# Start-up phase of the first feed-forward block: chunking of the modulation, token and weight loads, their prefetch order, and scheduling priorities

A Trainium2 kernel in Tile, reviewed for correctness before it was run.

## The reference

~~~python
import jax, jax.numpy as jnp
from jax import lax
import numpy as np
D_MODEL = 1024
BATCH = 1
SEQ = 256
DEPTH = 2
GRID_W = 64
CTX_LEN = 256
N_MIXERS = 3
D_FF = 2816
N_MOD = 9
ALPHA = (2 * DEPTH) ** 0.25
BETA = (8 * DEPTH) ** -0.25
LN_EPS = 1e-5
ML_INNER = 2 * D_MODEL
ML_HEADS = 4
ML_HEAD_DIM = ML_INNER // ML_HEADS
ML_QKV_BLOCK = 4
ML_CHUNK = 64
ML_CONV = 3
AT_HEADS = 16
AT_KV_HEADS = 4
AT_HEAD_DIM = 64
AT_WINDOW = 128
AT_BLOCK = 128
AT_SIDE_BLOCKS = -(-AT_WINDOW // AT_BLOCK)
ROPE_BASE = 10000.0
SC_WIDTH = 3
N_A = (DEPTH + 2) // N_MIXERS
N_B = (DEPTH + 1) // N_MIXERS
N_C = DEPTH // N_MIXERS
kernel_name = 'hybrid_mlstm_swa_shortconv_flow_backbone'
def layer_norm(x, g, b):
    xf = x.astype(jnp.float32)
    mu = xf.mean(-1, keepdims=True)
    var = jnp.mean(jnp.square(xf - mu), -1, keepdims=True)
    return ((xf - mu) * lax.rsqrt(var + LN_EPS) * g.astype(jnp.float32) + b.astype(jnp.float32)).astype(x.dtype)
def modulate(s, m, slot):
    return s * (1 + m[..., 3 * slot + 1, :]) + m[..., 3 * slot, :]
def gate_of(m, slot):
    return m[..., 3 * slot + 2, :]
def residual_post_norm(s, y, gate, weight, g, b):
    return layer_norm(ALPHA * s + weight * gate * y, g, b)
def swiglu(u, w_in, w_out):
    g, v = jnp.split(u @ w_in, 2, axis=-1)
    return (jax.nn.silu(g) * v) @ w_out
def dwconv_centred(u, w):
    K, C = w.shape
    return lax.conv_general_dilated(u, w[:, None, :], window_strides=(1,), padding=[(K // 2, K // 2)],
                                    dimension_numbers=('NWC', 'WIO', 'NWC'), feature_group_count=C)
def blockdiag(u, w):
    nblk, bs, _ = w.shape
    return jnp.einsum('blnc,ncd->blnd', u.reshape(u.shape[:2] + (nblk, bs)), w).reshape(u.shape)
def axial_rope(n_tokens, head_dim):
    rows_n = n_tokens // GRID_W
    rows = jnp.repeat(jnp.arange(rows_n), GRID_W).astype(jnp.float32)
    cols = jnp.tile(jnp.arange(GRID_W), rows_n).astype(jnp.float32)
    axis_dim = head_dim // 2
    freqs = ROPE_BASE ** (-jnp.arange(0, axis_dim, 2, dtype=jnp.float32) / axis_dim)
    ang = jnp.concatenate([rows[:, None] * freqs, cols[:, None] * freqs], axis=-1)
    return jnp.cos(ang), jnp.sin(ang)
def apply_rope(x, cos, sin):
    xf = x.astype(jnp.float32).reshape(x.shape[:-1] + (-1, 2))
    x1, x2 = xf[..., 0], xf[..., 1]
    return jnp.stack([x1 * cos - x2 * sin, x1 * sin + x2 * cos], axis=-1).reshape(x.shape).astype(x.dtype)
def sink_attend(q, k, v, mask, sink):
    G, R = q.shape[2], q.shape[3]
    s = jnp.einsum('bqgrd,bkgd->bgrqk', q, k).astype(jnp.float32)
    if mask is not None:
        s = jnp.where(mask, s, -jnp.inf)
    sk = sink.astype(jnp.float32).reshape(1, G, R, 1, 1)
    mx = jnp.maximum(s.max(-1, keepdims=True), sk)
    p = jnp.exp(s - mx)
    den = p.sum(-1, keepdims=True) + jnp.exp(sk - mx)
    return jnp.einsum('bgrqk,bkgd->bqgrd', (p / den).astype(v.dtype), v)
def window_attention(ul, uc, w_qkv, sink, w_o, ctx_out):
    B, S, _ = ul.shape
    Lc = uc.shape[1]
    H, G, d = AT_HEADS, AT_KV_HEADS, AT_HEAD_DIM
    R = H // G
    P = AT_SIDE_BLOCKS * AT_BLOCK
    nb = S // AT_BLOCK
    KW = (2 * AT_SIDE_BLOCKS + 1) * AT_BLOCK
    def proj(u):
        L = u.shape[1]
        q, k, v = jnp.split(u @ w_qkv, [H * d, (H + G) * d], axis=-1)
        return q.reshape(B, L, G, R, d) * d ** -0.5, k.reshape(B, L, G, d), v.reshape(B, L, G, d)
    ql, kl, vl = proj(ul)
    qc, kc, vc = proj(uc)
    cos, sin = axial_rope(S, d)
    ql = apply_rope(ql, cos[:, None, None], sin[:, None, None])
    kl = apply_rope(kl, cos[:, None], sin[:, None])
    def band(a):
        ab = jnp.pad(a, ((0, 0), (P, P), (0, 0), (0, 0))).reshape(B, nb + 2 * AT_SIDE_BLOCKS, AT_BLOCK, G, d)
        win = jnp.concatenate([ab[:, o:o + nb] for o in range(2 * AT_SIDE_BLOCKS + 1)], axis=2)
        return jnp.moveaxis(win, 1, 0)
    qb = jnp.moveaxis(ql.reshape(B, nb, AT_BLOCK, G, R, d), 1, 0)
    q_pos = jnp.arange(nb)[:, None] * AT_BLOCK + jnp.arange(AT_BLOCK)
    k_pos = jnp.arange(nb)[:, None] * AT_BLOCK - P + jnp.arange(KW)
    valid = ((jnp.abs(q_pos[:, :, None] - k_pos[:, None, :]) <= AT_WINDOW)
             & (k_pos >= 0)[:, None, :] & (k_pos < S)[:, None, :])
    mask = jnp.concatenate([valid, jnp.ones((nb, AT_BLOCK, Lc), dtype=bool)], axis=-1)
    def attend_block(args):
        q, kw, vw, m = args
        return sink_attend(q, jnp.concatenate([kw, kc], axis=1), jnp.concatenate([vw, vc], axis=1), m, sink)
    ol = lax.map(attend_block, (qb, band(kl), band(vl), mask))
    yl = jnp.moveaxis(ol, 0, 1).reshape(B, S, H * d) @ w_o
    yc = sink_attend(qc, kc, vc, None, sink).reshape(B, Lc, H * d) @ w_o if ctx_out else None
    return yl, yc
def mlstm_chunked(q, k, v, ig, fg, state):
    B, H, L, dh = q.shape
    T = ML_CHUNK
    nc = L // T
    k = k * dh ** -0.5
    chunk = lambda a: jnp.moveaxis(a.reshape((B, H, nc, T) + a.shape[3:]), 2, 0)
    logf = jax.nn.log_sigmoid(fg)
    causal = jnp.tril(jnp.ones((T, T), dtype=bool))
    def step(carry, inp):
        C, n, m = carry
        qc, kc, vc, ic, lf = inp
        b = jnp.cumsum(lf, axis=-1)
        g = b[..., -1]
        d_intra = jnp.where(causal, b[..., :, None] - b[..., None, :] + ic[..., None, :], -jnp.inf)
        d_inter = b + m[..., None]
        m_t = jnp.maximum(d_inter, d_intra.max(-1))
        w_intra = jnp.einsum('bhtd,bhsd->bhts', qc, kc) * jnp.exp(d_intra - m_t[..., None])
        w_inter = jnp.exp(d_inter - m_t)
        num = jnp.einsum('bhts,bhse->bhte', w_intra, vc) + w_inter[..., None] * jnp.einsum('bhtd,bhde->bhte', qc, C)
        den = w_intra.sum(-1) + w_inter * jnp.einsum('bhtd,bhd->bht', qc, n)
        h = num / jnp.maximum(jnp.abs(den), jnp.exp(-m_t))[..., None]
        a = g[..., None] - b + ic
        m_new = jnp.maximum(g + m, a.max(-1))
        w_s = jnp.exp(a - m_new[..., None])
        decay = jnp.exp(g + m - m_new)
        C = decay[..., None, None] * C + jnp.einsum('bhsd,bhse->bhde', kc * w_s[..., None], vc)
        n = decay[..., None] * n + jnp.einsum('bhs,bhsd->bhd', w_s, kc)
        return (C, n, m_new), h
    state, hs = lax.scan(step, state, (chunk(q), chunk(k), chunk(v), chunk(ig), chunk(logf)))
    return state, jnp.moveaxis(hs, 0, 2).reshape(B, H, L, dh)
def mlstm_mixer(ul, uc, w_up, conv_w, conv_b, w_qkv, w_if, b_if, skip, norm_g, w_down, ctx_out):
    E, H, dh = ML_INNER, ML_HEADS, ML_HEAD_DIM
    B = ul.shape[0]
    def prep(u):
        L = u.shape[1]
        xm, z = jnp.split(u @ w_up, 2, axis=-1)
        xc = jax.nn.silu(dwconv_centred(xm, conv_w) + conv_b)
        q, k, v = blockdiag(xc, w_qkv[0]), blockdiag(xc, w_qkv[1]), blockdiag(xm, w_qkv[2])
        gates = (jnp.einsum('ble,xeg->xbgl', q, w_if[:, :E]) + jnp.einsum('ble,xeg->xbgl', k, w_if[:, E:2 * E])
                 + jnp.einsum('ble,xeg->xbgl', v, w_if[:, 2 * E:])).astype(jnp.float32) \
            + b_if.astype(jnp.float32)[:, None, :, None]
        heads = lambda a: a.reshape(B, L, H, dh).transpose(0, 2, 1, 3).astype(jnp.float32)
        return xc, z, heads(q), heads(k), heads(v), gates
    p_c, p_l = prep(uc), prep(ul)
    zero = (jnp.zeros((B, H, dh, dh), jnp.float32), jnp.zeros((B, H, dh), jnp.float32), jnp.zeros((B, H), jnp.float32))
    def scan_dir(p, direction, state):
        q, k, v, gates = p[2:]
        ig, fg = gates[direction, :, :H], gates[direction, :, H:]
        if direction == 1:
            q, k, v, ig, fg = [jnp.flip(a, axis=2) for a in (q, k, v, ig, fg)]
        state, h = mlstm_chunked(q, k, v, ig, fg, state)
        return state, (jnp.flip(h, axis=2) if direction == 1 else h)
    st_f, hc_f = scan_dir(p_c, 0, zero)
    st_b, hc_b = scan_dir(p_c, 1, zero)
    _, hl_f = scan_dir(p_l, 0, st_f)
    _, hl_b = scan_dir(p_l, 1, st_b)
    def finish(p, h):
        xc, z = p[0], p[1]
        L = xc.shape[1]
        h = jax.nn.sigmoid(z.astype(jnp.float32)).reshape(B, L, H, dh) * h.transpose(0, 2, 1, 3)
        mu = h.mean(-1, keepdims=True)
        var = jnp.mean(jnp.square(h - mu), -1, keepdims=True)
        h = ((h - mu) * lax.rsqrt(var + LN_EPS) * norm_g.astype(jnp.float32).reshape(H, dh)).reshape(B, L, E)
        return (h.astype(xc.dtype) + skip * xc) @ w_down
    return finish(p_l, hl_f + hl_b), (finish(p_c, hc_f + hc_b) if ctx_out else None)
def short_conv_mixer(u, w_in, conv_w, w_out):
    bg, cg, xt = jnp.split(u @ w_in, 3, axis=-1)
    return (bg * dwconv_centred(cg * xt, conv_w)) @ w_out
def setup_inputs(seed: int = 0) -> dict:
    key = jax.random.key(seed)
    ks = jax.random.split(key, 26)
    f32 = jnp.float32
    nrm = lambda k, shape, s: jax.random.normal(k, shape, f32) * s
    D, E, H, F = D_MODEL, ML_INNER, ML_HEADS, D_FF
    at_cols = (AT_HEADS + 2 * AT_KV_HEADS) * AT_HEAD_DIM
    ml_b_if = jnp.concatenate([nrm(ks[15], (N_A, 2, H), 0.1),
                               jnp.linspace(3.0, 6.0, H, dtype=f32) + nrm(ks[16], (N_A, 2, H), 0.1)], axis=-1)
    return {
        'x': nrm(ks[0], (BATCH, SEQ, D), 1.0),
        'c': nrm(ks[1], (BATCH, D), 1.0),
        'ctx': nrm(ks[2], (BATCH, CTX_LEN, D), 1.0),
        'c_ctx': nrm(ks[3], (D,), 1.0),
        'mod_w': nrm(ks[4], (DEPTH, D, N_MOD * D), 0.5 * D ** -0.5),
        'mod_b': nrm(ks[5], (DEPTH, N_MOD * D), 0.02),
        'ln_g': 1.0 + nrm(ks[6], (DEPTH, 3, D), 0.02),
        'ln_b': nrm(ks[7], (DEPTH, 3, D), 0.02),
        'ffn_w_in': nrm(ks[8], (DEPTH, 2, D, 2 * F), D ** -0.5),
        'ffn_w_out': nrm(ks[9], (DEPTH, 2, F, D), BETA * F ** -0.5),
        'ml_w_up': nrm(ks[10], (N_A, D, 2 * E), D ** -0.5),
        'ml_conv_w': nrm(ks[11], (N_A, ML_CONV, E), ML_CONV ** -0.5),
        'ml_conv_b': nrm(ks[12], (N_A, E), 0.02),
        'ml_w_qkv': nrm(ks[13], (N_A, 3, E // ML_QKV_BLOCK, ML_QKV_BLOCK, ML_QKV_BLOCK), ML_QKV_BLOCK ** -0.5),
        'ml_w_if': nrm(ks[14], (N_A, 2, 3 * E, 2 * H), 0.1 * (3 * E) ** -0.5),
        'ml_b_if': ml_b_if,
        'ml_skip': 1.0 + nrm(ks[17], (N_A, E), 0.02),
        'ml_norm_g': 1.0 + nrm(ks[18], (N_A, E), 0.02),
        'ml_w_down': nrm(ks[19], (N_A, E, D), BETA * E ** -0.5),
        'at_w_qkv': nrm(ks[20], (N_B, D, at_cols), D ** -0.5),
        'at_sink': nrm(ks[21], (N_B, AT_HEADS), 0.5),
        'at_w_o': nrm(ks[22], (N_B, AT_HEADS * AT_HEAD_DIM, D), BETA * (AT_HEADS * AT_HEAD_DIM) ** -0.5),
        'sc_w_in': nrm(ks[23], (N_C, D, 3 * D), D ** -0.5),
        'sc_conv_w': nrm(ks[24], (N_C, SC_WIDTH, D), SC_WIDTH ** -0.5),
        'sc_w_out': nrm(ks[25], (N_C, D, D), BETA * D ** -0.5),
    }
def reference(x, c, ctx, c_ctx, mod_w, mod_b, ln_g, ln_b, ffn_w_in, ffn_w_out,
              ml_w_up, ml_conv_w, ml_conv_b, ml_w_qkv, ml_w_if, ml_b_if, ml_skip, ml_norm_g, ml_w_down,
              at_w_qkv, at_sink, at_w_o, sc_w_in, sc_conv_w, sc_w_out):
    B = x.shape[0]
    lat_cond = jax.nn.silu(c)
    ctx_cond = jax.nn.silu(c_ctx)
    h, hc = x, ctx
    for i in range(DEPTH):
        kind, j, last = i % N_MIXERS, i // N_MIXERS, i == DEPTH - 1
        m_l = (lat_cond @ mod_w[i] + mod_b[i]).reshape(B, 1, N_MOD, D_MODEL)
        m_c = (ctx_cond @ mod_w[i] + mod_b[i]).reshape(N_MOD, D_MODEL)
        h = residual_post_norm(h, swiglu(modulate(h, m_l, 0), ffn_w_in[i, 0], ffn_w_out[i, 0]),
                               gate_of(m_l, 0), 0.5, ln_g[i, 0], ln_b[i, 0])
        hc = residual_post_norm(hc, swiglu(modulate(hc, m_c, 0), ffn_w_in[i, 0], ffn_w_out[i, 0]),
                                gate_of(m_c, 0), 0.5, ln_g[i, 0], ln_b[i, 0])
        ul, uc = modulate(h, m_l, 1), modulate(hc, m_c, 1)
        if kind == 0:
            yl, yc = mlstm_mixer(ul, uc, ml_w_up[j], ml_conv_w[j], ml_conv_b[j], ml_w_qkv[j], ml_w_if[j],
                                 ml_b_if[j], ml_skip[j], ml_norm_g[j], ml_w_down[j], not last)
        elif kind == 1:
            yl, yc = window_attention(ul, uc, at_w_qkv[j], at_sink[j], at_w_o[j], not last)
        else:
            yl = short_conv_mixer(ul, sc_w_in[j], sc_conv_w[j], sc_w_out[j])
            yc = None if last else short_conv_mixer(uc, sc_w_in[j], sc_conv_w[j], sc_w_out[j])
        h = residual_post_norm(h, yl, gate_of(m_l, 1), 1.0, ln_g[i, 1], ln_b[i, 1])
        h = residual_post_norm(h, swiglu(modulate(h, m_l, 2), ffn_w_in[i, 1], ffn_w_out[i, 1]),
                               gate_of(m_l, 2), 0.5, ln_g[i, 2], ln_b[i, 2])
        if not last:
            hc = residual_post_norm(hc, yc, gate_of(m_c, 1), 1.0, ln_g[i, 1], ln_b[i, 1])
            hc = residual_post_norm(hc, swiglu(modulate(hc, m_c, 2), ffn_w_in[i, 1], ffn_w_out[i, 1]),
                                    gate_of(m_c, 2), 0.5, ln_g[i, 2], ln_b[i, 2])
    return h
_drawn_inputs = setup_inputs
def setup_inputs(seed=0):
    import zlib
    import numpy as np
    out = dict(_drawn_inputs(seed))
    spreads = {}
    factors = {'mod_b': 3.791,
     'ml_conv_b': 7.44,
     'ml_w_if': 8.0,
     'ml_skip': 54.704,
     'ml_norm_g': 35.645,
     'at_sink': 64.0}
    for name, (base, spread) in spreads.items():
        noise = np.random.default_rng([zlib.crc32(name.encode()), seed]).standard_normal(out[name].shape)
        drawn = base * np.exp(spread * noise) if base else spread * noise
        out[name] = __import__('jax').numpy.asarray(drawn.astype(out[name].dtype))
    for name, factor in factors.items():
        out[name] = (out[name] * factor).astype(out[name].dtype)
    return out
~~~

## The kernel before

This version passed the check below.

Parts that the change does not touch are left out, as marked.

~~~python
from contextlib import ExitStack
import numpy as np
import concourse.bass as bass
import concourse.tile as tile
from concourse import mybir
F32 = mybir.dt.float32
F32R = mybir.dt.float32r
BF16 = mybir.dt.bfloat16
I32 = mybir.dt.int32
U32 = mybir.dt.uint32
AF = mybir.ActivationFunctionType
ALU = mybir.AluOpType
AX = mybir.AxisListType
PSUM = bass.MemoryType.PSUM
D = 1024
F = 2816
KD = D // 128
ALPHA = 2.0 ** 0.5
EPS = 1e-5
C0, C1, ALL = slice(0, 256), slice(256, 512), slice(0, 512)
BIG = 1e30
N_ACT, N_W, N_RAW, N_MRAW, W_CAP = 56, 22, 3, 3, 20
MLP, ZP, ATP, HNP, VP = (2,), (1, 3), (2,), (1,), (1, 3)
LAT = (1700, 3500, 3000, 2000, 2200)
SOLO, RY, ST, LT = 2000, 14000, 2500, 1500
WY, HY, HT, MN, XM = 5000, 8000, 10000, 2, 4
ML, MY, MZ, MW, MG, CALM, CM = 2000, 1500, 3000, 2000, (0, 4000), 10000, 80000
HOLD, WARM = 6, (4, 3)
TURN = 5500
# ... lines 30 to 32 left out
class Slots:
    def __init__(s, pool, n, cols, tag):
        s.pool, s.cols, s.tag, s.free, s.held = pool, cols, tag, list(range(n)), {}
    def take(s, dt=F32, name="t"):
        assert s.free, ("no slot", name, sorted(n for n, _ in s.held.values()))
        i = s.free.pop(0)
        t = s.pool.tile([128, s.cols], dt, tag=f"{s.tag}{i}", name=name)
        s.held[t.tensor.name] = name, i
        return t
    def give(s, *tiles):
        for t in tiles:
            if isinstance(t, (list, tuple)):
# ... lines 45 to 47 left out
class Norm:
    def __init__(s, k, gb, AB, halves):
# ... lines 50 to 61 left out
        s.ag = k.sp.tile([128, 2, 8], F32, tag="ag", name="ag", bufs=2)
# ... lines 63 to 84 left out
    def finish(s, cs):
        k, nc = s.k, s.k.nc
        P = nc.gpsimd
# ... lines 88 to 100 left out
        w = [k.sp.tile([128, 2], F32, tag=f"ln{n}", name="ln", bufs=2) for n in range(4)]
# ... lines 102 to 130 left out
        for d in range(KD):
            r = k.as_[d][:, cs]
            nc.vector.tensor_tensor(out=r, in0=r, in1=y, op=ALU.mult)
            A, B = s.AB
# ... lines 135 to 140 left out
class Last:
    def __init__(s, k):
# ... lines 143 to 147 left out
        s.st = k.sp.tile([128, 2, 4, 6], F32, tag="fst", name="fst", bufs=1)
# ... lines 149 to 163 left out
    def finish(s, cs):
        k, nc, V = s.k, s.k.nc, s.k.nc.vector
        yield s.all
        mv = k.sp.tile([128, 2, 2], F32, tag="fmv", name="fmv", bufs=1)
        w = [k.sp.tile([128, 2], F32, tag=f"fw{n}", name="fw", bufs=1) for n in range(3)]
# ... lines 169 to 177 left out
        for n in range(4):
            t, h = divmod(n, 2)
            if n < 3:
                V.scalar_tensor_tensor(out=f[n], in0=f[n], scalar=y[:, t:t + 1], in1=s.gb[2 + h], op0=ALU.mult, op1=ALU.add)
            else:
                nc.scalar.activation(f[n], f[n], AF.Copy, scale=y[:, t:t + 1])
                nc.gpsimd.tensor_tensor(out=f[n], in0=f[n], in1=s.gb[2 + h], op=ALU.add)
            nc.sync.dma_start(k.out[t * 128:(t + 1) * 128, h * 512:(h + 1) * 512], f[n])
        s.done.t = k.T
class Kern:
    def __init__(k, tc, ins, out, es):
        k.tc, k.nc, k.i, k.out = tc, tc.nc, ins, out
        pool = lambda name, bufs, **kw: es.enter_context(tc.tile_pool(name=name, bufs=bufs, **kw))
        k.cst = pool("cst", 1)
        slots = pool("slots", 1)
        k.ap, k.wp = Slots(slots, N_ACT, 512, "a"), Slots(slots, N_W, 512, "w")
        k.rp, k.mp = Slots(slots, N_RAW, 2048, "r"), Slots(slots, N_MRAW, 1024, "m")
        k.pp = pool("ps", 8, space=PSUM)
        k.sp = pool("small", 4)
# ... lines 197 to 201 left out
        k.calm = Ev(0.0)
        k.res = {c.start: Ev(0.0) for c in (C0, C1)}
    def c_(k, shape, name, dt=F32):
        return k.cst.tile(shape, dt, tag=name, name=name)
    def a(k, dt=F32, name="a"):
        return k.ap.take(dt, name)
    def free(k, *tiles):
        k.ap.give(*tiles)
    def ps(k, name="ps"):
        return k.pp.tile([128, 512], F32, tag="p", name=name)
    def w(k):
        return k.wp.take(F32R, "w")
    def spawn(k, gen, prio):
        k.tasks.append([prio, len(k.tasks), gen, k.T])
        k.tasks.sort(key=lambda t: t[:2])
    def drive(k):
# ... lines 218 to 223 left out
        while k.tasks:
# ... lines 225 to 234 left out
            except StopIteration:
                k.tasks.remove(t)
    def mm(k, out, lhsT, rhs, start, stop, tp=None, share=1):
        kw = {} if tp is None else {"tile_position": tp}
        k.nc.tensor.matmul(out, lhsT=lhsT, rhs=rhs, start=start, stop=stop, skip_group_check=True, **kw)
        n = 1
# ... lines 241 to 246 left out
    def keep_warm(k, n):
        p = k.ps("warm")
        for _ in range(n):
            k.mm(p[:, 0:128], k.ident, k.ident, True, True)
    def moving(k, x, cols, whole=True):
        return x[0] if len(x) == 1 and whole else k.hl(x, cols)
    def mm3(k, out, w, x, start, stop):
        if not isinstance(x, tuple):
            k.mm(out, w[0], x, start, False)
            k.mm(out[:, C1], w[1], x[:, C1], False, stop)
            return
        k.mm(out, w[0], x[0], start, False)
        k.mm(out, w[0], x[1], False, False)
        k.mm(out, w[1], x[0], False, stop)
    def plan_raw(k, load, items):
        r = {"load": load, "tile": None, "left": len(items), "at": None}
        k.plan.append(("raw", r))
        for it in items:
            k.plan.append(("w", r) + it)
    def pump(k, key=None):
        while k.p_raw < len(k.plan) and (k.plan[k.p_raw][0] == "w" or k.raws_out < N_RAW):
            kind, r = k.plan[k.p_raw][:2]
            if kind == "raw":
                r["tile"] = k.rp.take(name="raw")
                r["load"](r["tile"])
                k.dma_t = max(k.dma_t, k.T) + 3000
                r["at"] = k.dma_t + 2500
                k.raws_out += 1
            k.p_raw += 1
        while k.p_w < k.p_raw:
            e = k.plan[k.p_w]
            if e[0] == "w":
                r, name, n, split = e[1:]
                if k.w_out + n > W_CAP:
                    break
                if r["at"] > k.T and key is None:
                    break
                k.w_out += n
                k.parts[name] = (split(r["tile"]), n, max(k.T, r["at"]) + 1500)
                r["left"] -= 1
                if r["left"] == 0:
                    k.raws_out -= 1
                    k.rp.give(r["tile"])
                if name == key:
                    key = None
            k.p_w += 1
    def need(k, key):
        while key not in k.parts:
            was = (k.p_raw, k.p_w)
            k.pump(key)
# ... lines 297 to 301 left out
    def done(k, *keys):
        for key in keys:
            parts, n, _ = k.parts.pop(key)
            k.w_out -= n
            k.wp.give(parts)
    def split(k, view, n, pool=False):
        hi, lo = k.w(), k.w()
        w = view.shape[-1]
        h, l = (x[:, 0:n * w].rearrange("p (a b) -> p a b", a=n) for x in (hi, lo))
        with k.tc.high_priority(offset=-200 if k.calm.t is None else 0):
            k.nc.scalar.activation(h, view, AF.Copy)
            (k.nc.gpsimd if pool else k.nc.vector).tensor_tensor(out=l, in0=view, in1=h.bitcast(F32), op=ALU.subtract)
        return h, l
    def plan_cols(k, name, w, c0, n, raw_only=False):
        def load(r):
            k.nc.sync.dma_start(r[:, 0:1024 * n].rearrange("p (a b) -> p a b", a=8), w[:, c0:c0 + 128 * n].rearrange("(a p) c -> p a c", p=128))
        def split(i):
            return lambda r: [k.split(r[:, 0:1024 * n].rearrange("p (a b) -> p a b", a=8)[:, 4 * h:4 * h + 4, i * 128:i * 128 + 128], 4) for h in range(2)]
        k.plan_raw(load, [(name + (i,), 4, split(i)) for i in range(n)])
    def plan_tokmaj(k, name, w, c0, pool=()):
        def load(r):
            k.nc.sync.dma_start(r.rearrange("p (a b) -> p a b", a=8), w[:, c0:c0 + 256].rearrange("(a p) c -> p a c", p=128))
        k.plan_raw(load, [(name, 8, lambda r: [k.split(r.rearrange("p (a b) -> p a b", a=8)[:, 2 * a:2 * a + 2, :], 2, a in pool) for a in range(4)])])
    def plan_up(k, l, j, ms):
        w = k.i["ffn_w_in"][l, j]
        ms = list(ms)
        while ms:
            n = 2 if len(ms) > 1 and ms[0] % 2 == 0 else 1
            mark = len(k.plan)
            for s in range(2):
                k.plan_cols(("up", l, j, s, ms[0]), w, s * F + ms[0] * 128, n)
                for i in range(n):
                    k.key_up[l, j, ms[0] + i, s] = ("up", l, j, s, ms[0], i)
            seg = k.plan[mark:]
            raws, its = [e for e in seg if e[0] == "raw"], [e for e in seg if e[0] == "w"]
            its.sort(key=lambda e: (e[2][-1], e[2][3]))
            k.plan[mark:] = raws + its
            ms = ms[n:]
    def plan_down(k, name, w, n, pool=()):
        for dp in range(4):
            r0 = 0
            while r0 < n:
                kn = min(6 if n > 8 else 8, n - r0)
                def load(r, r0=r0, kn=kn, dp=dp):
                    k.nc.sync.dma_start(r[:, 0:256 * kn].rearrange("p (a b) -> p a b", a=kn),
                                        w[r0 * 128:(r0 + kn) * 128, dp * 256:dp * 256 + 256].rearrange("(a p) c -> p a c", p=128))
                def split(a, kn=kn):
                    return lambda r: k.split(r[:, 0:256 * kn].rearrange("p (a b) -> p a b", a=kn)[:, a:a + 2, :], 2, a in pool)
                k.plan_raw(load, [(name + (dp, r0 + a), 2, split(a)) for a in range(0, kn, 2)])
                r0 += kn
    def setup(k):
        nc = k.nc
        k.par = k.c_([128, k.i["par"].shape[1]], "par")
        nc.sync.dma_start(k.par[:, 0:256], k.i["par"][:, 0:256])
        k.ident = k.c_([128, 128], "ident")
        nc.gpsimd.dma_start(k.ident, k.i["ident"])
        nc.gpsimd.dma_start(k.par[:, 256:], k.i["par"][:, 256:])
        k.cst2 = k.c_([128, 320], "cst2")
        nc.gpsimd.dma_start(k.cst2, k.i["cst2"])
        P = lambda o, n: k.par[:, o:o + n]
        k.lng = [[P((l * 3 + j) * 8, 8) for j in range(3)] for l in range(2)]
        k.lnb = [[P(48 + (l * 3 + j) * 8, 8) for j in range(3)] for l in range(2)]
        k.modb = [P(96 + l * 72, 72).rearrange("p (j t) -> p j t", j=9) for l in range(2)]
        cs = k.cs = k.c_([128, 16], "cs")
        nc.scalar.activation(cs, P(240, 16), AF.Silu)
        k.cw = k.c_([128, 8, 34], "cw")
        nc.vector.memset(k.cw, 0.0)
        nc.vector.tensor_copy(k.cw[:, :, 2:4], cs.rearrange("p (c t) -> p t c", c=2))
        k.ones = {}
        for n in (128, 1024):
            o = k.c_([128, 1], f"ones{n}")
            nc.vector.memset(o, 1.0 / n)
            k.ones[n] = o.to_broadcast([128, 128])
        k.ones1 = o
        k.one1 = k.c_([128, 1], "one1")
        nc.vector.memset(k.one1, 1.0)
        k.mhalf = k.c_([128, 4], "mhalf")
        nc.vector.memset(k.mhalf, -0.5)
        k.mod = [k.c_([128, 9, 8, 2], f"mod{l}") for l in range(2)]
        k.mod_ev = {}
        k.mask4 = k.cst2[:, 0:32]
        k.trif = k.cst2[:, 32:160]
        k.trib = k.cst2[:, 160:288]
        k.one = lambda n: k.cst2[:, 288:289].to_broadcast([128, n])
        k.sel16 = k.cst2[:, 296:312]
        k.bif = k.par[:, 704:720]
        k.convw = [k.par[:, 720 + 16 * t:736 + 16 * t] for t in range(3)]
        k.convb = k.par[:, 768:784]
        k.skip = k.par[:, 784:800]
        k.normg = k.par[:, 800:816]
    def mods(k, l, j):
        nc, V = k.nc, k.nc.vector
        raws = []
        def load(t):
            raw = k.mp.take(name="mraw")
            nc.sync.dma_start(raw, k.i["mod_w"][l, t * 128:(t + 1) * 128, j * D:(j + 1) * D])
            k.dma_t = max(k.dma_t, k.T) + 1500
            raws.append((raw, k.dma_t + 2500))
        for t in range(N_MRAW):
            load(t)
        acc = None
        for t in range(KD):
            raw, at = raws[t]
            yield [Ev(at + ML), k.calm]
            if t == 0:
                acc = [k.a(name="macc") for _ in range(4)]
            for c in range(2):
                for cd in range(2):
                    r, cf, o = raw[:, 512 * c:512 * c + 512], k.cs[:, 8 * cd + t:8 * cd + t + 1], acc[2 * c + cd]
                    if t == 0:
                        nc.scalar.activation(o, r, AF.Copy, scale=cf)
                    else:
                        V.scalar_tensor_tensor(out=o, in0=r, scalar=cf, in1=o, op0=ALU.mult, op1=ALU.add)
                yield MY
            k.mp.give(raw)
            if t + N_MRAW < KD:
                load(t + N_MRAW)
        yield [Ev(k.T + MZ), k.calm]
        p = k.ps("msum")
        for g in range(4):
            k.mm(p[32 * g:32 * g + 32], k.one1.to_broadcast([128, 32]), acc[g], True, True, (0, 32 * g), 4)
        ev = acc[0]
        with k.tc.high_priority(offset=400):
            nc.scalar.activation(ev, p, AF.Copy)
        k.free(acc[1:])
        yield MW
        tp = k.ps("mtp")
        for b in range(4):
            k.tr(tp[:, b * 128:(b + 1) * 128], ev[:, b * 128:(b + 1) * 128])
        k.free(ev)
        V.tensor_tensor(out=k.mod[l][:, j].rearrange("p (c b) t -> p c b t", c=2),
                        in0=tp.rearrange("p (b c t r) -> p c b t r", b=4, c=2, t=2)[:, :, :, :, 0],
                        in1=k.modb[l][:, j].rearrange("p (c b) -> p c b", c=2).unsqueeze(3).to_broadcast([128, 2, 4, 2]), op=ALU.add)
    def mod_out(k, l, items, ev):
        nc = k.nc
        tp = k.ps("mtp")
        for b in range(2):
            k.tr(tp[:, b * 128:(b + 1) * 128], ev[:, b * 128:(b + 1) * 128])
        k.free(ev)
        red = k.sp.tile([128, 2, 4], F32, tag="mred", name="mred")
        with k.tc.high_priority(offset=400):
            nc.vector.tensor_reduce(out=red, in_=tp[:, 0:256].rearrange("p (b g r) -> p b r g", b=2, g=4)[:, :, 0:4, :], axis=AX.X, op=ALU.add)
        for q, (j, c) in enumerate(items):
            nc.vector.tensor_tensor(out=k.mod[l][:, j, 2 * c:2 * c + 2, :], in0=red[:, :, 2 * q:2 * q + 2],
                                    in1=k.modb[l][:, j, 2 * c:2 * c + 2].unsqueeze(2).to_broadcast([128, 2, 2]), op=ALU.add)
    def mod_stream(k, l, js):
        for j in js:
            yield from k.mods(l, j)
            k.mod_ev[l, j].t = k.T + 1000
            yield MG[l]
    def mod_wait(k, l, js):
        yield [k.mod_ev[l, j] for j in js]
    def coef(k, l, s, gb, name):
        nc = k.nc
        A, B = k.c_([128, 8, 2], name + "A"), k.c_([128, 8, 2], name + "B")
        sc, sh = k.mod[l][:, 3 * s + 1], k.mod[l][:, 3 * s]
        g, b = gb
        for c in range(2):
            nc.vector.scalar_tensor_tensor(out=A[:, :, c], in0=sc[:, :, c], scalar=1.0, in1=g, op0=ALU.add, op1=ALU.mult)
            nc.vector.scalar_tensor_tensor(out=B[:, :, c], in0=sc[:, :, c], scalar=1.0, in1=b, op0=ALU.add, op1=ALU.mult)
        nc.vector.tensor_tensor(out=B, in0=B, in1=sh, op=ALU.add)
        return A, B
    def gates(k, l, s, wt):
        G = k.c_([128, 8, 2], f"gate{l}{s}")
        k.nc.vector.tensor_scalar(out=G, in0=k.mod[l][:, 3 * s + 2], scalar1=wt, scalar2=None, op0=ALU.mult)
        return G
    def hilo(k, src, name, cols=ALL, pool=False):
        x = (k.a(F32R, name + "p"),) if cols == C1 else (k.a(F32R, name + "h"), k.a(F32R, name + "l"))
        hi, lo = k.hl(x, cols)
        k.nc.scalar.activation(hi, src, AF.Copy)
        (k.nc.gpsimd if pool else k.nc.vector).tensor_tensor(out=lo, in0=src, in1=hi.bitcast(F32), op=ALU.subtract)
        return x
    def hl(k, x, cols):
        return (x[0][:, C1], x[0][:, C0]) if len(x) == 1 else (x[0][:, cols], x[1][:, cols])
    def modulate(k, n, A, B, cs, u):
        nc = k.nc
        f = k.a(name="uf")
        hi, lo = k.hl(u, cs)
        nc.scalar.activation(hi, n, AF.Identity, bias=B, scale=A)
        nc.vector.tensor_scalar(out=f[:, cs], in0=n, scalar1=A, scalar2=B, op0=ALU.mult, op1=ALU.add)
        nc.vector.tensor_tensor(out=lo, in0=f[:, cs], in1=hi.bitcast(F32), op=ALU.subtract)
        k.free(f)
    def new_u(k, solo=False):
        return [(k.a(F32R, f"up{t}"),) for t in range(KD)] if solo else [(k.a(F32R, f"uh{t}"), k.a(F32R, f"ul{t}")) for t in range(KD)]
    def start(k, n0):
        nc = k.nc
        w_in = k.i["ffn_w_in"][0, 0]
        W = n0 * 128
        raws = {}
        def load(c):
            fc = slice(c * 256, c * 256 + 256)
            m, held = [], []
            for j in range(2):
                for h in range(4):
                    t = k.a(name="m0")
                    nc.sync.dma_start(t.rearrange("p (a b) -> p a b", a=2),
                                      k.i["mod_w"][0, h * 256:(h + 1) * 256, j * D + c * 256:j * D + c * 256 + 256].rearrange("(a p) c -> p a c", p=128))
                    m += [t[:, 0:256], t[:, 256:512]]
                    held.append(t)
            tok = []
            for name in ("ctx", "x"):
                t = k.a(name="tok")
                nc.sync.dma_start(t.rearrange("p (a b) -> p a b", a=2), k.i[name][:, fc].rearrange("(a p) c -> p a c", p=128))
                tok += [t[:, 0:256], t[:, 256:512]]
                held.append(t)
            r = k.rp.take(name="raw")
            rv = r[:, 0:4 * W].rearrange("p (s a b) -> p s a b", s=2, a=2)
            for s in range(2):
                nc.sync.dma_start(rv[:, s], w_in[fc, s * F:s * F + W].rearrange("(a p) c -> p a c", p=128))
            raws[c] = m, tok, rv, held
        def products(c):
            acc = k.ps("macc")
            m = raws[c][0]
            for i in range(16):
                q, t = divmod(i, 8)
                o, g = 2 - 2 * q, t % 4
                k.mm(acc[32 * g:32 * g + 32, 0:256], k.cw[:, t, o:o + 32], m[i], i < 4, i >= 12, (0, 32 * g), 4)
            ev = k.a(name="mev")
            nc.scalar.activation(ev[:, 0:256], acc[:, 0:256], AF.Copy)
            return ev
        def streams(c):
            tok = raws[c][1]
            out = []
            for e in range(2):
                p = k.ps("xT")
                for t in range(4):
                    k.tr(p[:, t * 128:(t + 1) * 128], tok[t][:, e * 128:(e + 1) * 128])
                x = k.a(name="x0")
                nc.vector.tensor_copy(x, p)
                nc.gpsimd.tensor_scalar(out=k.as_[2 * c + e], in0=x, scalar1=ALPHA, scalar2=None, op0=ALU.mult)
                out.append(x)
            k.free(raws[c][3])
            return out
        def inputs(c, ev, xs):
            k.mod_out(0, [(0, c), (1, c)], ev)
            nc.vector.tensor_scalar(out=A[:, 2 * c:2 * c + 2], in0=k.mod[0][:, 1, 2 * c:2 * c + 2], scalar1=1.0, scalar2=None, op0=ALU.add)
            for e in range(2):
                d = 2 * c + e
                for cs, cd in ((C0, 1), (C1, 0)):
                    k.modulate(xs[e][:, cs], A[:, d, cd:cd + 1], k.mod[0][:, 0, d, cd:cd + 1], cs, u[d])
                k.free(xs[e])
        load(0)
        k.as_ = [k.a(name="as") for _ in range(KD)]
        u = k.u = k.new_u()
        A = k.c_([128, 8, 2], "A0")
        gv = [[k.ps("gv") for _ in range(2)] for _ in range(n0)]
        load(1)
        ev, xs = products(0), streams(0)
        inputs(0, ev, xs)
        for c in range(4):
            rv = raws[c][2]
            hl = []
            for i in range(4):
                a, s = divmod(i, 2)
                hi, lo = k.w(), k.w()
                nc.scalar.activation(hi[:, 0:W], rv[:, s, a, :], AF.Copy)
                nc.vector.tensor_tensor(out=lo[:, 0:W], in0=rv[:, s, a, :], in1=hi[:, 0:W].bitcast(F32), op=ALU.subtract)
                hl.append((hi, lo))
            k.rp.give(rv)
            for i in range(4):
                if c < 3 and i == int(c == 0):
                    ev, xs = products(c + 1), streams(c + 1)
                a, s = divmod(i, 2)
                t = 2 * c + a
                for m in range(n0):
                    ms = slice(m * 128, (m + 1) * 128)
                    k.mm3(gv[m][s], (hl[i][0][:, ms], hl[i][1][:, ms]), u[t], t == 0, t == KD - 1)
                if c < 3 and i == int(c == 0):
                    inputs(c + 1, ev, xs)
            k.wp.give(hl)
            del raws[c]
            if c < 2:
                load(c + 2)
        k.h0 = [k.glu(gv[m], ALL) for m in range(n0)]
    def glu(k, gv, cols):
        nc = k.nc
        sg = k.a(name="sg")
        if cols == C1:
            for p, o in zip(gv, (C1, C0)):
                nc.scalar.activation(sg[:, o], p[:, C0], AF.Copy)
                nc.vector.tensor_tensor(out=sg[:, o], in0=sg[:, o], in1=p[:, C1], op=ALU.add)
            nc.scalar.activation(sg[:, C1], sg[:, C1], AF.Silu)
            nc.vector.tensor_tensor(out=sg[:, C1], in0=sg[:, C1], in1=sg[:, C0], op=ALU.mult)
        else:
            nc.scalar.activation(sg[:, cols], gv[0][:, cols], AF.Silu)
            nc.vector.tensor_tensor(out=sg[:, cols], in0=sg[:, cols], in1=gv[1][:, cols], op=ALU.mult)
        h = k.hilo(sg[:, cols], "h", cols)
        k.free(sg)
        return h
    def apply(k, p, pc, u, cols):
        for t in range(KD):
            wh, wl = pc[t // 4]
            k.mm3(p if len(u[t]) == 1 else p[:, cols], (wh[:, t % 4], wl[:, t % 4]), k.moving(u[t], cols), t == 0, t == KD - 1)
            yield 0
    def g_up(k, l, j, u, ms, cols, h):
        for m in ms:
            gv = []
            for s in range(2):
                key = k.key_up[l, j, m, s]
                pc = yield from k.need(key)
                p = k.ps("gv")
                yield from k.apply(p, pc, u, cols)
                k.done(key)
                gv.append(p)
            h.append(k.glu(gv, cols))
    def g_first(k, l, j, n, norm, halves, h):
        gv = [[k.ps("gv") for _ in range(2)] for _ in range(n)]
        yield from k.g_heads([p for g in gv for p in g], [k.key_up[l, j, m, s] for m in range(n) for s in range(2)], norm, halves)
        cols = slice(halves[0].start, halves[-1].stop)
        for g in gv:
            h.append(k.glu(g, cols))
    def g_heads(k, ps, keys, norm, halves, more=None):
        for n, cs in enumerate(halves):
            yield norm.ready[cs.start]
            u = norm.u
            pcs = []
            for key in keys:
                pcs.append((yield from k.need(key)))
            for t in range(KD):
                for p, pc in zip(ps, pcs):
                    wh, wl = pc[t // 4]
                    k.mm3(p if len(u[t]) == 1 else p[:, cs], (wh[:, t % 4], wl[:, t % 4]), k.moving(u[t], cs), t == 0, t == KD - 1)
                    yield 0
                if more:
                    more(n, t)
        k.done(*keys)
    def g_down(k, name, n, h, G, halves, norm=None, sweep=False):
        nc = k.nc
        yield [k.res[c.start] for c in halves]
        whole = norm is None and halves == (C1,)
        both, split = tuple(halves), norm is not None and len(halves) > 1
        if sweep and split:
            runs = [(dp, (c,), 0, n) for c in halves for dp in range(4)]
        elif split:
            c0, c1 = halves
            m = n - HOLD
            runs = [(0, both, 0, n), (1, both, 0, n), (2, both, 0, m), (2, (c0,), m, n), (3, (c0,), 0, n), (2, (c1,), m, n), (3, (c1,), 0, n)]
            runs = [r for r in runs if r[2] < r[3]]
        else:
            runs = [(dp, both, 0, n) for dp in range(4)]
        uses, rows = {}, {}
        for dp, cs, t0, t1 in runs:
            for t in range(t0, t1):
                uses[dp, t // 2] = uses.get((dp, t // 2), 0) + 1
                rows[t] = rows.get(t, 0) + 1
        ys = {}
        for dp, run, t0, t1 in runs:
            alone = norm is not None and len(run) == 1
            later = split and run == (halves[1],)
            cols = slice(run[0].start, run[-1].stop)
            if norm and (dp == 2 or sweep) and k.calm.t is not None:
                k.calm = Ev()
            if t0 == 0:
                ys[dp] = [k.ps("y"), k.ps("y")]
            def out(e):
                d = 2 * dp + e
                with k.tc.high_priority(offset=300 if later and not (sweep and dp < 3) else 0):
                    for cs in run:
                        c = 0 if cs == C1 else 1
                        for part in (C0, C1) if whole else (cs,):
                            nc.vector.scalar_tensor_tensor(out=k.as_[d][:, cs], in0=ys[dp][e][:, part], scalar=G[:, d, c:c + 1],
                                                           in1=k.as_[d][:, cs], op0=ALU.mult, op1=ALU.add)
                    if norm:
                        norm.add(d, cols)
            for es in ((0,), (1,)) if alone and not later and dp == 3 else ((0, 1),):
                for t in range(t0, t1):
                    key = name + (dp, t - t % 2)
# ... lines 669 to 683 left out
                if t1 == n:
                    for e in es:
                        out(e)
                        yield 0
            if alone and dp == 3:
                k.spawn(norm.finish(run[0]), 1)
    def rsqrt(k, v, y, t, pool):
        P, V = k.nc.gpsimd, k.nc.vector
# ... lines 692 to 702 left out
    def g_ffn(k, l, j, u, s, halves, h0, mk_norm):
        cols = slice(halves[0].start, halves[-1].stop)
        h = list(h0)
        yield from k.g_up(l, j, u, range(len(h0), 12), cols, h)
        yield from k.mod_wait(l, [3 * s + 2])
        G = k.gates(l, s, 0.5)
# ... lines 709 to 727 left out
    def plan_ml_setup(k):
        def load(s):
            return lambda r: k.nc.sync.dma_start(r[:, 0:1024], k.i["wif"][s])
        for s in range(3):
            k.plan_raw(load(s), [(("wif", s), 0, lambda r, s=s: k.ml_fold(r, s))])
    def ml_blocks(k):
        nc, V = k.nc, k.nc.vector
# ... lines 735 to 739 left out
        pin = k.tc.keep_in_program_order
        pin(V.tensor_tensor(out=tv, in0=bkr, in1=k.b3[0].unsqueeze(2).to_broadcast([128, 16, 4, 4]), op=ALU.mult))
        m = k.c_([128, 16, 4], "mqk")
        V.tensor_reduce(out=m, in_=tv, axis=AX.X, op=ALU.add)
        k.free(t)
        mh, ml = k.c_([128, 16, 4], "mqkh", F32R), k.c_([128, 16, 4], "mqkl", F32R)
        V.tensor_copy(mh, m)
        V.tensor_tensor(out=ml, in0=m, in1=mh.bitcast(F32), op=ALU.subtract)
        k.mq = (mh, ml)
        k.gw = []
        k.rsr = k.c_([64, 8], "rsr", F32R)
        pin(V.tensor_copy(k.rsr, k.cst2[0:64, 312:320]))
        k.order = k.c_([128, 2, 128], "order")
        for x, m in enumerate((k.trib, k.trif)):
            pin(V.tensor_scalar(out=k.order[:, x, :], in0=m, scalar1=BIG, scalar2=-BIG, op0=ALU.mult, op1=ALU.add))
    def ml_fold(k, r, s):
        nc, V = k.nc, k.nc.vector
        rv = r[:, 0:1024].rearrange("p (j d g) -> p j d g", j=16, d=4)
        pr = r[:, 1024:2048].rearrange("p (j d g) -> p j d g", j=16, d=4)
        V.tensor_tensor(out=pr, in0=rv, in1=k.b3[s].unsqueeze(3).to_broadcast([128, 16, 4, 16]), op=ALU.mult)
        q = k.a(name="gw")
        if s != 1:
            V.memset(q, 0.0)
            k.gw.append(q.rearrange("p (j g) -> p j g", g=32))
        o = q.rearrange("p (j g) -> p j g", g=32)[:, :, 0:16]
        V.tensor_reduce(out=o, in_=pr.rearrange("p j d g -> p j g d"), axis=AX.X, op=ALU.add)
        if s == 1:
            V.tensor_tensor(out=k.gw[0][:, :, 0:16], in0=k.gw[0][:, :, 0:16], in1=o, op=ALU.add)
            k.free(q)
    def blockdiag(k, compact, j0, dt, name):
# ... lines 770 to 773 left out
        k.nc.vector.tensor_tensor(out=o.rearrange("p (j n c) -> p j n c", j=4, c=4),
                                  in0=src.unsqueeze(2).to_broadcast([128, 4, 32, 4]),
                                  in1=k.mask4.unsqueeze(1).unsqueeze(3).to_broadcast([128, 4, 32, 4]), op=ALU.mult)
        return o
    def plan_ml(k):
# ... lines 779 to 788 left out
    def key_xm(k, j):
        return ("xm", j, 0) if j in (0, 2, 3) else ("xm", 0, 1) if j == 1 else ("xm", j - j % 2, j % 2)
    def tok_major(k, o, u, tok, pc, first):
        for t in range(KD):
            w = (pc[t // 2][0][:, t % 2], pc[t // 2][1][:, t % 2])
            uh, ul = u[t][0][:, tok], u[t][1][:, tok]
            k.mm(o, uh, w[0], t == 0 and first, False)
            k.mm(o, uh, w[1], False, False)
            k.mm(o, ul, w[0], False, t == KD - 1)
            yield 0
    def g_ml_main(k, norm, G, mk_norm):
        yield norm.ready[0]
        u = norm.u
        xm = [k.ps("xm") for _ in range(XM)]
        yield from k.g_heads(xm, [k.key_xm(j) for j in range(XM)], norm, (C0, C1))
        k.calm.t = k.T + CM
        for j in range(XM):
            k.spawn(k.g_tile(j, xm[j]), 5)
        yield [k.res[c.start] for c in (C0, C1)]
        for d in range(KD):
            k.nc.gpsimd.dma_start(k.rs[d], k.as_[d])
        k.free(k.as_)
        for j in range(XM, 16):
            key = k.key_xm(j)
# ... lines 813 to 822 left out
        for q in range(8):
            pc = yield from k.need(("z", q))
            for tp in range(2):
                p = k.ps("z")
                for th in range(2):
                    tok = slice((2 * tp + th) * 128, (2 * tp + th + 1) * 128)
                    yield from k.tok_major(p[:, th * 256:(th + 1) * 256], u, tok, pc, th == 0)
                zt = k.a(name="zt")
                k.nc.scalar.activation(zt, p, AF.Tanh, scale=0.5)
# ... lines 832 to 839 left out
        G = G()
# ... lines 841 to 846 left out
        return norm
    def store(k, to, src, tile, ev=None):
        yield ST
        k.nc.sync.dma_start(to, src)
# ... lines 851 to 853 left out
    def g_tile(k, j, p):
# ... lines 855 to 904 left out
        if jj == 3:
            S = []
# ... lines 907 to 914 left out
    def g_gates(k):
        nc, V = k.nc, k.nc.vector
        yield k.tile_ev[15]
        sm = lambda shape, name: k.sp.tile([128] + shape, F32, tag=name, name=name, bufs=1)
# ... lines 919 to 925 left out
        G = sm([4, 2, 2, 4], "G")
# ... lines 927 to 976 left out
    def g_weights(k, h):
# ... lines 978 to 996 left out
        def chain(t):
            S = k.S[h][0][:, t * 256:(t + 1) * 256] if t < 2 else k.S[h][t - 1]
            den = k.sp.tile([128, 2, 2], F32, tag="den", name="den", bufs=4)
            V.memset(den, 0.0)
            W = []
# ... lines 1002 to 1012 left out
            rc = k.sp.tile([128, 2], F32, tag="rc", name="rc", bufs=4)
# ... lines 1014 to 1025 left out
        A = {}
# ... lines 1027 to 1045 left out
    def g_head(k, h):
        nc, V = k.nc, k.nc.vector
        E = slice(h * 512, (h + 1) * 512)
# ... lines 1049 to 1055 left out
        AT = [k.hilo(f, "AT", pool=n in ATP) for n, f in enumerate(k.AT[h].v)]
# ... lines 1057 to 1062 left out
        st = k.sp.tile([128, 4, 6], F32, tag="bst", name="bst", bufs=2)
        mv = k.sp.tile([128, 4, 2], F32, tag="bmv", name="bmv", bufs=2)
# ... lines 1065 to 1078 left out
        ve = k.sp.tile([128, 4], F32, tag="ve", name="ve", bufs=2)
        V.tensor_scalar(out=ve, in0=mv[:, :, 1], scalar1=4 * EPS, scalar2=None, op0=ALU.add)
        with k.tc.high_priority(offset=400):
            rs = k.rsqrt(ve, *(k.sp.tile([128, 4], F32, tag="rsn", name="rsn", bufs=4) for _ in range(2)), False)
# ... lines 1083 to 1103 left out
    def g_mlstm(k, norm, G, mk_norm):
        for n, shape in (("zs", [4, 128, 2048]), ("vs", [4, 128, 2048]), ("xs", [16, 128, 512]), ("rs", [8, 128, 512])):
            setattr(k, n, k.dp.tile(shape, F32, tag=n, name=n))
# ... lines 1107 to 1112 left out
    def plan_at(k):
# ... lines 1114 to 1116 left out
        for gp in range(2):
            for kh in range(2):
                def load(r, kh=kh, gp=gp):
                    k.nc.sync.dma_start(r.rearrange("p (a b) -> p a b", a=4),
                                        w[kh * 512:(kh + 1) * 512, gp * 512:(gp + 1) * 512].rearrange("(a p) c -> p a c", p=128))
# ... lines 1122 to 1131 left out
        k.plan_down(("wo",), k.i["at_w_o"], 8)
    def rope(k, f, n, ev):
        nc, V = k.nc, k.nc.vector
        w = slice(512 - 256 * n, 512)
# ... lines 1136 to 1147 left out
    def g_attention(k, norm, G, mk_norm):
# ... lines 1149 to 1158 left out
        k.sink, k.nsink = k.par[:, 816:832], k.sp.tile([128, 16], F32, tag="nsink", name="nsink", bufs=1)
# ... lines 1160 to 1203 left out
        G = G()
# ... lines 1205 to 1207 left out
    def g_units(k):
# ... lines 1209 to 1211 left out
        def scores(i):
# ... lines 1213 to 1225 left out
            sm = k.sp.tile([128, 4, 2], F32, tag="smx", name="smx", bufs=6)
# ... lines 1227 to 1295 left out
    def g_all(k, todo):
        BOTH = (C0, C1)
# ... lines 1298 to 1344 left out
def _layout(I):
# ... lines 1346 to 1368 left out
    return {
        "x": I["x"][0], "ctx": I["ctx"][0], "par": np.concatenate(par, 1), "lnrow": np.concatenate([_rows(I[n][1, 2]) for n in ("ln_g", "ln_b")], 1), "ident": np.eye(128, dtype=f), "cst2": c, "wif": wif,
        "rope": np.concatenate([np.tile(cos, (2, 1)), np.tile(sin, (2, 1))], 1).astype(f), "swap": (p[:, None] == (p ^ 1)).astype(f),
# ... lines 1372 to 1374 left out
def kernel(**inputs):
# ... lines 1376 to 1380 left out
    ins = {n[3:]: nc.dram_tensor(n, v.shape, mybir.dt.from_np(v.dtype), kind="ExternalInput").ap() for n, v in laid.items()}
    out = nc.dram_tensor("out", (256, 1024), F32, kind="ExternalOutput").ap()
# ... lines 1383 to 1387 left out
~~~

## The change

The opening phase computed the first two modulation vectors, the transposed token streams and the first up-projection tiles in four chunks of 256 features. The change splits the first 256 features into two chunks of 128, so that the first matmuls can begin after about half the data has arrived. It also issues loads further ahead: three chunks are in flight, and a weight raw tile is shared by the two small chunks. The steps that produce the modulated input are raised in priority so that the tensor engine waits less for them.

~~~diff
--- before.py
+++ after.py
@@ -431,20 +431,19 @@
         k.free(ev)
         V.tensor_tensor(out=k.mod[l][:, j].rearrange("p (c b) t -> p c b t", c=2),
                         in0=tp.rearrange("p (b c t r) -> p c b t r", b=4, c=2, t=2)[:, :, :, :, 0],
                         in1=k.modb[l][:, j].rearrange("p (c b) -> p c b", c=2).unsqueeze(3).to_broadcast([128, 2, 4, 2]), op=ALU.add)
-    def mod_out(k, l, items, ev):
+    def mod_out(k, l, js, d, n, ev):
         nc = k.nc
         tp = k.ps("mtp")
-        for b in range(2):
+        for b in range(n):
             k.tr(tp[:, b * 128:(b + 1) * 128], ev[:, b * 128:(b + 1) * 128])
         k.free(ev)
         red = k.sp.tile([128, 2, 4], F32, tag="mred", name="mred")
-        with k.tc.high_priority(offset=400):
-            nc.vector.tensor_reduce(out=red, in_=tp[:, 0:256].rearrange("p (b g r) -> p b r g", b=2, g=4)[:, :, 0:4, :], axis=AX.X, op=ALU.add)
-        for q, (j, c) in enumerate(items):
-            nc.vector.tensor_tensor(out=k.mod[l][:, j, 2 * c:2 * c + 2, :], in0=red[:, :, 2 * q:2 * q + 2],
-                                    in1=k.modb[l][:, j, 2 * c:2 * c + 2].unsqueeze(2).to_broadcast([128, 2, 2]), op=ALU.add)
+        nc.vector.tensor_reduce(out=red[:, 0:n], in_=tp[:, 0:128 * n].rearrange("p (b g r) -> p b r g", b=n, g=4)[:, :, 0:4, :], axis=AX.X, op=ALU.add)
+        for q, j in enumerate(js):
+            nc.vector.tensor_tensor(out=k.mod[l][:, j, d:d + n, :], in0=red[:, 0:n, 2 * q:2 * q + 2],
+                                    in1=k.modb[l][:, j, d:d + n].unsqueeze(2).to_broadcast([128, n, 2]), op=ALU.add)
     def mod_stream(k, l, js):
         for j in js:
             yield from k.mods(l, j)
             k.mod_ev[l, j].t = k.T + 1000
@@ -486,93 +485,107 @@
     def start(k, n0):
         nc = k.nc
         w_in = k.i["ffn_w_in"][0, 0]
         W = n0 * 128
-        raws = {}
+        chunks = [(0, 1), (1, 1), (2, 2), (4, 2), (6, 2)]
+        raws, wt = {}, {}
         def load(c):
-            fc = slice(c * 256, c * 256 + 256)
+            d, n = chunks[c]
+            w, b = 128 * n, 4 // n
+            fc = slice(d * 128, d * 128 + w)
             m, held = [], []
             for j in range(2):
-                for h in range(4):
+                for h in range(8 // b):
                     t = k.a(name="m0")
-                    nc.sync.dma_start(t.rearrange("p (a b) -> p a b", a=2),
-                                      k.i["mod_w"][0, h * 256:(h + 1) * 256, j * D + c * 256:j * D + c * 256 + 256].rearrange("(a p) c -> p a c", p=128))
-                    m += [t[:, 0:256], t[:, 256:512]]
+                    nc.sync.dma_start(t.rearrange("p (a b) -> p a b", a=b),
+                                      k.i["mod_w"][0, h * b * 128:(h + 1) * b * 128, j * D + d * 128:j * D + d * 128 + w].rearrange("(a p) c -> p a c", p=128))
+                    m += [t[:, a * w:(a + 1) * w] for a in range(b)]
                     held.append(t)
-            tok = []
+            tok, x = [], None
             for name in ("ctx", "x"):
-                t = k.a(name="tok")
-                nc.sync.dma_start(t.rearrange("p (a b) -> p a b", a=2), k.i[name][:, fc].rearrange("(a p) c -> p a c", p=128))
-                tok += [t[:, 0:256], t[:, 256:512]]
-                held.append(t)
-            r = k.rp.take(name="raw")
-            rv = r[:, 0:4 * W].rearrange("p (s a b) -> p s a b", s=2, a=2)
-            for s in range(2):
-                nc.sync.dma_start(rv[:, s], w_in[fc, s * F:s * F + W].rearrange("(a p) c -> p a c", p=128))
-            raws[c] = m, tok, rv, held
+                if not tok or n == 2:
+                    x = k.a(name="tok")
+                    held.append(x)
+                o = 256 * len(tok) // 2 if n == 1 else 0
+                nc.sync.dma_start(x[:, o:o + 2 * w].rearrange("p (a b) -> p a b", a=2), k.i[name][:, fc].rearrange("(a p) c -> p a c", p=128))
+                tok += [x[:, o:o + w], x[:, o + w:o + 2 * w]]
+            if d % 2 == 0:
+                r = k.rp.take(name="raw")
+                rv = r[:, 0:4 * W].rearrange("p (s a b) -> p s a b", s=2, a=2)
+                for s in range(2):
+                    nc.sync.dma_start(rv[:, s], w_in[d * 128:d * 128 + 256, s * F:s * F + W].rearrange("(a p) c -> p a c", p=128))
+                wt[d // 2] = rv
+            raws[c] = m, tok, held
         def products(c):
+            w = 128 * chunks[c][1]
             acc = k.ps("macc")
             m = raws[c][0]
             for i in range(16):
                 q, t = divmod(i, 8)
                 o, g = 2 - 2 * q, t % 4
-                k.mm(acc[32 * g:32 * g + 32, 0:256], k.cw[:, t, o:o + 32], m[i], i < 4, i >= 12, (0, 32 * g), 4)
+                k.mm(acc[32 * g:32 * g + 32, 0:w], k.cw[:, t, o:o + 32], m[i], i < 4, i >= 12, (0, 32 * g), 4)
             ev = k.a(name="mev")
-            nc.scalar.activation(ev[:, 0:256], acc[:, 0:256], AF.Copy)
+            with k.tc.high_priority(offset=400):
+                nc.scalar.activation(ev[:, 0:w], acc[:, 0:w], AF.Copy)
             return ev
         def streams(c):
+            d, n = chunks[c]
             tok = raws[c][1]
             out = []
-            for e in range(2):
+            for e in range(n):
                 p = k.ps("xT")
                 for t in range(4):
                     k.tr(p[:, t * 128:(t + 1) * 128], tok[t][:, e * 128:(e + 1) * 128])
                 x = k.a(name="x0")
                 nc.vector.tensor_copy(x, p)
-                nc.gpsimd.tensor_scalar(out=k.as_[2 * c + e], in0=x, scalar1=ALPHA, scalar2=None, op0=ALU.mult)
+                nc.gpsimd.tensor_scalar(out=k.as_[d + e], in0=x, scalar1=ALPHA, scalar2=None, op0=ALU.mult)
                 out.append(x)
-            k.free(raws[c][3])
+            k.free(raws[c][2])
+            del raws[c]
             return out
         def inputs(c, ev, xs):
-            k.mod_out(0, [(0, c), (1, c)], ev)
-            nc.vector.tensor_scalar(out=A[:, 2 * c:2 * c + 2], in0=k.mod[0][:, 1, 2 * c:2 * c + 2], scalar1=1.0, scalar2=None, op0=ALU.add)
-            for e in range(2):
-                d = 2 * c + e
-                for cs, cd in ((C0, 1), (C1, 0)):
-                    k.modulate(xs[e][:, cs], A[:, d, cd:cd + 1], k.mod[0][:, 0, d, cd:cd + 1], cs, u[d])
-                k.free(xs[e])
+            d0, n = chunks[c]
+            with k.tc.high_priority(offset=400):
+                k.mod_out(0, (0, 1), d0, n, ev)
+                nc.vector.tensor_scalar(out=A[:, d0:d0 + n], in0=k.mod[0][:, 1, d0:d0 + n], scalar1=1.0, scalar2=None, op0=ALU.add)
+                for e in range(n):
+                    d = d0 + e
+                    for cs, cd in ((C0, 1), (C1, 0)):
+                        k.modulate(xs[e][:, cs], A[:, d, cd:cd + 1], k.mod[0][:, 0, d, cd:cd + 1], cs, u[d])
+                    k.free(xs[e])
         load(0)
         k.as_ = [k.a(name="as") for _ in range(KD)]
         u = k.u = k.new_u()
         A = k.c_([128, 8, 2], "A0")
         gv = [[k.ps("gv") for _ in range(2)] for _ in range(n0)]
         load(1)
         ev, xs = products(0), streams(0)
         inputs(0, ev, xs)
-        for c in range(4):
-            rv = raws[c][2]
+        load(2)
+        at = (0, 1, 1, 0)
+        for c, (d0, n) in enumerate(chunks):
+            runs = [(a, s) for a in range(n) for s in range(2)]
             hl = []
-            for i in range(4):
-                a, s = divmod(i, 2)
+            for a, s in runs:
+                rv = wt[d0 // 2][:, s, d0 % 2 + a, :]
                 hi, lo = k.w(), k.w()
-                nc.scalar.activation(hi[:, 0:W], rv[:, s, a, :], AF.Copy)
-                nc.vector.tensor_tensor(out=lo[:, 0:W], in0=rv[:, s, a, :], in1=hi[:, 0:W].bitcast(F32), op=ALU.subtract)
+                nc.scalar.activation(hi[:, 0:W], rv, AF.Copy)
+                nc.vector.tensor_tensor(out=lo[:, 0:W], in0=rv, in1=hi[:, 0:W].bitcast(F32), op=ALU.subtract)
                 hl.append((hi, lo))
-            k.rp.give(rv)
-            for i in range(4):
-                if c < 3 and i == int(c == 0):
+            if (d0 + n) % 2 == 0:
+                k.rp.give(wt.pop(d0 // 2))
+            for i, (a, s) in enumerate(runs):
+                if c < 4 and i == at[c]:
                     ev, xs = products(c + 1), streams(c + 1)
-                a, s = divmod(i, 2)
-                t = 2 * c + a
+                    if c + 3 < 5:
+                        load(c + 3)
+                t = d0 + a
                 for m in range(n0):
                     ms = slice(m * 128, (m + 1) * 128)
                     k.mm3(gv[m][s], (hl[i][0][:, ms], hl[i][1][:, ms]), u[t], t == 0, t == KD - 1)
-                if c < 3 and i == int(c == 0):
+                if c < 4 and i == at[c]:
                     inputs(c + 1, ev, xs)
             k.wp.give(hl)
-            del raws[c]
-            if c < 2:
-                load(c + 2)
         k.h0 = [k.glu(gv[m], ALL) for m in range(n0)]
     def glu(k, gv, cols):
         nc = k.nc
         sg = k.a(name="sg")
~~~

## The check

The check is the build for the chip, then a run in the instruction-level simulator with its race detector on. The run must end, and the outputs must be finite and agree with the reference within bounds. The ways it can end:

A. it passes
B. a data race: two accesses to the same memory (SBUF, PSUM or DRAM) that nothing orders, a PSUM bank conflict among them
C. a semaphore race: a wait that different increments can meet, or an increment or clear that is not ordered with a wait and can change what the wait sees
D. deadlock or hang: instructions wait on each other for ever, whether the build finds the cycle, the simulator stops, or the run times out
E. NaN or inf turns up in an output or on the way
F. wrong values: finite, but they differ from the reference by more than the check allows
G. a read of memory that was never written or still holds another tile's data, or an access out of bounds
H. the build refuses the kernel: no space, an operand or instruction that the hardware rules do not allow, or a check of the builder such as low-precision accumulation
I. the chip stops the program with an error

## The review, before the run

The arithmetic is meant to stay the same, so the risks are slot budgets, use after release, and indexing for the new chunk width.

**Raw slots (3).** `load` takes one only when `d % 2 == 0`, so chunks 0, 2, 3 and 4 take one each. Chunks 0 and 2 are loaded before the loop, and `load(3)` at c=0 brings the count to three, the whole pool. At c=1, `(d0 + n) % 2 == 0` gives back `wt.pop(0)` before the inner loop, and `load(4)` follows at i=1. The last reads of that tile are the c=1 splits, traced before the give. The peak is exactly 3, against 2 before. It would fail only if another holder existed during `start`, and none is visible.

**Activation slots (56).** `as_` and `u` hold 24. A small chunk holds 4 + 1 = 5 and a large one 8 + 2 = 10.
- At c=0 the count goes 39, then 41 with `ev` and one `x0`, 36 after the free, and 46 after `load(3)`.
- At c=1 it goes 44, 47, 37, then 47 after `load(4)`. In `inputs`, `ev` is freed before `uf` is taken, so 47 holds.

The old peak was also 47.

**Split weight slots (22).** At most 8 are held, and `k.wp.give(hl)` follows the matmuls.

**Use after release.** `products(c + 1)` is evaluated before `streams(c + 1)`, which frees the load tiles and deletes the entry. `ev` is freed after its transposes and `xs[e]` after both `modulate` calls. No freed tile is touched later in trace order.

**Order of production.** `at = (0, 1, 1, 0)` fits run lengths 2, 2, 4, 4, so each `inputs(c + 1)` is traced exactly once, before chunk c+1's matmuls. Each `raws[c + 1]` exists by then: loads 0–2 come first, 3 at c=0 and 4 at c=1.

**PSUM.** The `gv` tiles stay live while `macc`, `xT` and `mtp` are short-lived, each evacuated directly after it is filled. In code order the live count never exceeds the `gv` tiles plus one. The priority block now covers PE transposes that first write `mtp`. First writes within one tag keep code order, so a promoted transpose cannot take a bank ahead of an earlier `gv` tile. The earliest untraced work can always proceed, so no slot cycle forms.

**Accumulation flags.** In `products`, `i < 4` starts one group per 32-partition quadrant and `i >= 12` stops it. The PSUM page of the Trainium skill makes the clear per bank and quadrant, so the four groups do not disturb one another. For `gv`, t still runs 0 to 7 in order, with start at 0 and stop at 7.

**Indexing.**
- For n=1, b=4: `h * b + a` covers row blocks 0–7, and `m` has 16 views of width 128, matching `cw[:, t, ...]`.
- Token offset `256 * len(tok) // 2` gives 0 then 256, filling the shared tile with ctx then x.
- `wt[d0 // 2][:, s, d0 % 2 + a, :]` selects row block 1 for chunk 1, and a for the large chunks.
- `mod_out` rearranges `tp[:, 0:128 * n]` to [128, n, 32, 4], keeps r in 0..3, and reduces to [128, n, 4], matching `red[:, 0:n]`. Columns `2 * q` are modulation j, as before.

**Uninitialised reads.** `acc`, `ev`, `tp` and `red` are read only over the written w or n columns. `A`, `mod[0][:, 0:2]`, `as_` and `u` are covered for all eight d.

**Ordering and races.** All semaphores are generated from tile accesses. The two DMAs into one `tok` tile write disjoint halves. `x0` is still read by the GpSimd scaling, and its slot release depends on that read.

**Numerics.** Products, sums and hi/lo splits have the same operands and the same order. Summed matmul widths are unchanged: 16 × 1024 columns in `products`.

**Least trusted place.** The three-deep raw prefetch, with zero spare slots, and the changed `mod_out` signature, if an omitted line still called it the old way. The visible code shows one caller, and `mods` does its own reduction.

Chances: A 91%, B 1%, C 0.5%, D 2.5%, E 0.5%, F 1.5%, G 1%, H 1.5%, I 0.5%.

Forecast: A.

## The result

The version passed the check. It also gave the right result on a Trainium2 chip.

## Why

The diff changes widths, loop bounds, slot lifetimes and priorities. It adds no hand-written semaphore. What could break was therefore counts, indices and the order of slot reuse.

**Raw slots.** `k.rp` has `N_RAW` = 3 slots. `load` takes one only under `if d % 2 == 0:`, so the loads of chunks 0, 2, 3 and 4 each take one. Loads 0 and 2 are issued before the loop and load 3 in trip c=0, which makes three. In trip c=1 the release `k.rp.give(wt.pop(d0 // 2))` stands after the splits and before the inner loop. `load(4)` then finds one slot free. With the release placed next to `k.wp.give(hl)`, that load would have met `assert s.free` while the kernel was built (not run).

**Activation slots.** `as_` and `u` hold 24, a small chunk 5, a large one 10. In trip c=1 the visible code holds 24 + 10 + 10 = 44. `ev` and two `x0` make 47, `k.free(raws[c][2])` brings it to 37, and `load(4)` makes 47 again. The limit is 56. If `load(c + 3)` stood before `products` and `streams`, the count would reach 44 + 10 + 1 + 2 = 57 and the assertion would stop the build (not run).

**The shared weight tile.** Chunks 0 and 1 read one raw tile through `wt[d0 // 2][:, s, d0 % 2 + a, :]`. Chunk 0 gets row block 0 and chunk 1 row block 1. Without `d0 % 2`, chunk 1 would have multiplied block 0's weights by block 1's activations, giving finite wrong values (not run).

**Narrow chunks and unwritten memory.** With n=1 only `ev[:, 0:128]` and `tp[:, 0:128]` are written. `mod_out` follows with `range(n)`, `tp[:, 0:128 * n]`, `b=n` and `red[:, 0:n]`. A leftover `range(2)` would have transposed columns of `ev` that its own writes never covered (not run).

**The modulation index.** `o = 2 - 2 * q` puts modulation j=q at rows 2q and 2q+1 of each 32-row group. The reduction keeps `0:4`, and `red[:, 0:n, 2 * q:2 * q + 2]` picks the same pair. For n=1 the four views of a tile give row blocks `4 * h + a`, in the order in which `products` indexes `m[i]` and `k.cw[:, t, ...]`.

**Accumulation over uneven chunks.** `t = d0 + a` runs 0 to 7 over the five chunks, so `t == 0` and `t == KD - 1` each hold once per `gv` tile. A PSUM tile of [128, 512] F32 fills one 2 KiB bank. Per the Trainium skill's "PSUM — Partial Sum Buffer", an opening matmul clears bits only in its own bank and quadrants, so the `macc` groups and transposes in other tiles leave the partial sums of `gv` alone.

**Priorities.** Raising `inputs` lets its ScalarE and VectorE instructions move ahead of other ready work, but Tile still makes them wait for their operands. First writes under the PSUM tag keep code order; in trip c=0 that is the `macc` and `xT` of chunk 1, then `gv[m][0]`, then the `mtp` of chunk 1, then `gv[m][1]`. The short-lived tiles are each read out at once, so the need is 2·`n0` + 1 of 8 banks, as it was before the change.

**Not settled.** The call that sets `n0`, most of the body of `give` and anything holding slots before `start` are left out. The passing run shows that they fit. No run with a part left out is shown, and no time is given, so whether the new chunking is faster remains open.

## On a chip

The Trainium skill's page "PSUM — Partial Sum Buffer" says that PSUM bits inherited from an earlier kernel persist on the core; here the accumulations of `start` into `acc` and `gv` open with a start flag. The reported chip run gave the right result, but its timing is not shown.

## The review in hindsight

The forecast was right. The deciding steps were the two slot counts, "The peak is exactly 3, against 2 before" and the trip-by-trip activation count ending at 47 of 56. Together with the index checks of `d0 % 2 + a` and `tp[:, 0:128 * n]`, they closed the places where halving a chunk most easily goes wrong.

One step was thinner than the rest. The review says "In code order the live count never exceeds the `gv` tiles plus one" and concludes that no slot cycle forms, without comparing that count with the eight banks. The bound is 2·`n0` + 1 ≤ 8, so `n0` may be at most 3. The call that sets `n0` is left out, but the diff does not change that requirement and the earlier version passed with it. That argument was available and would have closed the point.

## What to carry to other kernels

When a loop is re-cut into uneven chunks and its loads move further ahead, recount each slot pool trip by trip, with every take and give in code order; a prefetch that moves across one release can change whether it fits. Then follow the narrow chunk through each consumer and check that no width, view or reduction still assumes the old size. For a resource shared by two chunks, check that taking it, indexing it and giving it back follow the same grouping.
